# Re-staging of the GLA per-chunk work (intra-chunk scores, state update, chunk output, gated output) across the projection hook slots

A Trainium2 kernel in Tile, reviewed for correctness before it was run.

## The reference

~~~python
import math
import jax, jax.numpy as jnp
from jax import lax
import numpy as np
D_MODEL = 1024
BATCH = 1
SEQ = 1024
DEPTH = 1
N_MIXERS = 2
NORM_EPS = 1e-6
GLA_HEADS = 4
GLA_DK = D_MODEL // 2
GLA_DV = D_MODEL
GLA_DK_HEAD = GLA_DK // GLA_HEADS
GLA_DV_HEAD = GLA_DV // GLA_HEADS
GLA_RANK = 16
GLA_TAU = 16.0
GLA_CHUNK = 64
GLA_IN = 2 * GLA_DK + GLA_DV + GLA_RANK + GLA_DV
DSW_HEADS = 16
DSW_HEAD_DIM = D_MODEL // DSW_HEADS
DSW_WIDTH = DSW_HEADS * DSW_HEAD_DIM
DSW_GROUPS = ((128, 1), (512, 4), (2048, 16))
N_GROUPS = len(DSW_GROUPS)
DSW_IN = N_GROUPS * 3 * DSW_WIDTH + DSW_WIDTH
REL_BUCKETS = 32
REL_MAX_DIST = 2048
kernel_name = "hybrid_gla_dilated_swa_adaln"
def rmsnorm(x, g):
    x32 = x.astype(jnp.float32)
    y = x32 * lax.rsqrt(jnp.mean(x32 * x32, axis=-1, keepdims=True) + NORM_EPS)
    return y.astype(x.dtype) * g
def t5_causal_bucket(n):
    max_exact = REL_BUCKETS // 2
    nf = np.maximum(n, 1).astype(np.float32)
    large = max_exact + (np.log(nf / max_exact) / math.log(REL_MAX_DIST / max_exact)
                         * (REL_BUCKETS - max_exact)).astype(np.int32)
    large = np.minimum(large, REL_BUCKETS - 1)
    return np.where(n < max_exact, n, large).astype(np.int32)
def gla_mixer(h, w_in, w_alpha, b_alpha, norm_g, w_out):
    B, S, _ = h.shape
    H, dk, dv, C = GLA_HEADS, GLA_DK_HEAD, GLA_DV_HEAD, GLA_CHUNK
    nc = S // C
    proj = h @ w_in
    q, k, v, g_lr, r = jnp.split(
        proj, [GLA_DK, 2 * GLA_DK, 2 * GLA_DK + GLA_DV, 2 * GLA_DK + GLA_DV + GLA_RANK], axis=-1)
    log_a = jax.nn.log_sigmoid((g_lr @ w_alpha + b_alpha).astype(jnp.float32)) / GLA_TAU
    def chunks(t, d):
        return t.astype(jnp.float32).reshape(B, nc, C, H, d).transpose(0, 3, 1, 2, 4)
    q = chunks(q, dk) * (dk ** -0.5)
    k = chunks(k, dk)
    v = chunks(v, dv)
    b = jnp.cumsum(chunks(log_a, dk), axis=3)
    mid = b[:, :, :, C // 2:C // 2 + 1]
    a_intra = jnp.einsum('bhnid,bhnjd->bhnij', q * jnp.exp(b - mid), k * jnp.exp(mid - b))
    causal = jnp.tril(jnp.ones((C, C), dtype=bool))
    a_intra = jnp.where(causal, a_intra, 0.0)
    o = jnp.einsum('bhnij,bhnje->bhnie', a_intra, v)
    b_last = b[:, :, :, -1:]
    kv = jnp.einsum('bhnjd,bhnje->bhnde', k * jnp.exp(b_last - b), v)
    decay = jnp.exp(b_last[:, :, :, 0])
    def step(state, inp):
        dec, kv_n = inp
        return dec[..., None] * state + kv_n, state
    _, states = lax.scan(step, jnp.zeros((B, H, dk, dv), jnp.float32),
                         (decay.transpose(2, 0, 1, 3), kv.transpose(2, 0, 1, 3, 4)))
    o = o + jnp.einsum('bhnid,nbhde->bhnie', q * jnp.exp(b), states)
    o = o.transpose(0, 2, 3, 1, 4).reshape(B, S, H, dv)
    o = rmsnorm(o, norm_g)
    o = o.reshape(B, S, GLA_DV).astype(h.dtype) * jax.nn.silu(r)
    return o @ w_out
def dilated_group_attn(q, k, v, rel_bias, window, dil):
    B, S, H, Dh = q.shape
    span = window // dil
    L = S // dil
    nb = -(-L // span)
    Lp = nb * span
    def to_sub(t):
        t = t.reshape(B, L, dil, H, Dh).transpose(0, 2, 3, 1, 4)
        return jnp.pad(t, ((0, 0), (0, 0), (0, 0), (0, Lp - L), (0, 0)))
    def banded(t):
        tp = jnp.pad(to_sub(t), ((0, 0), (0, 0), (0, 0), (span, 0), (0, 0)))
        prev = tp[:, :, :, :Lp].reshape(B, dil, H, nb, span, Dh)
        cur = tp[:, :, :, span:].reshape(B, dil, H, nb, span, Dh)
        return jnp.concatenate([prev, cur], axis=-2)
    qs = to_sub(q).reshape(B, dil, H, nb, span, Dh)
    kb, vb = banded(k), banded(v)
    qi = np.arange(span)[:, None]
    kj = np.arange(2 * span)[None, :]
    steps = qi + span - kj
    in_window = (steps >= 0) & (steps <= span)
    bucket = t5_causal_bucket(np.clip(steps, 0, span) * dil)
    bias = rel_bias[bucket].transpose(2, 0, 1).astype(jnp.float32)
    first_block = (np.arange(nb) == 0)[:, None, None]
    mask = in_window[None] & (~first_block | (kj >= span)[None])
    logits = jnp.einsum('bdhnqe,bdhnke->bdhnqk', qs, kb).astype(jnp.float32) * (Dh ** -0.5)
    logits = jnp.where(mask, logits + bias[:, None], -jnp.inf)
    lse = jax.nn.logsumexp(logits, axis=-1)
    p = jnp.exp(logits - lse[..., None])
    o = jnp.einsum('bdhnqk,bdhnke->bdhnqe', p.astype(vb.dtype), vb)
    o = o.reshape(B, dil, H, Lp, Dh)[:, :, :, :L].transpose(0, 3, 1, 2, 4).reshape(B, S, H, Dh)
    lse = lse.reshape(B, dil, H, Lp)[:, :, :, :L].transpose(0, 3, 1, 2).reshape(B, S, H)
    return o, lse
def dilated_mixer(h, w_in, w_out, rel_bias):
    B, S, _ = h.shape
    proj = h @ w_in
    qkv = proj[..., :N_GROUPS * 3 * DSW_WIDTH].reshape(B, S, N_GROUPS, 3, DSW_HEADS, DSW_HEAD_DIM)
    gate = proj[..., N_GROUPS * 3 * DSW_WIDTH:]
    outs, lses = [], []
    for g, (window, dil) in enumerate(DSW_GROUPS):
        o, lse = dilated_group_attn(qkv[:, :, g, 0], qkv[:, :, g, 1], qkv[:, :, g, 2],
                                    rel_bias, window, dil)
        outs.append(o)
        lses.append(lse)
    w = jax.nn.softmax(jnp.stack(lses, axis=0), axis=0)
    o = jnp.sum(w[..., None] * jnp.stack(outs, axis=0).astype(jnp.float32), axis=0)
    o = o.reshape(B, S, DSW_WIDTH).astype(h.dtype) * jax.nn.silu(gate)
    return o @ w_out
def setup_inputs(seed: int = 0) -> dict:
    key = jax.random.key(seed)
    ks = jax.random.split(key, 16)
    n_gla = (DEPTH + N_MIXERS - 1) // N_MIXERS
    n_dsw = DEPTH // N_MIXERS
    nrm = jax.random.normal
    f32 = jnp.float32
    return {
        "x": nrm(ks[0], (BATCH, SEQ, D_MODEL), f32),
        "c": nrm(ks[1], (BATCH, D_MODEL), f32),
        "ada_w": nrm(ks[2], (DEPTH, D_MODEL, 3 * D_MODEL), f32) * D_MODEL ** -0.5,
        "ada_b": nrm(ks[3], (DEPTH, 3 * D_MODEL), f32) * 0.02,
        "norm_g": 1.0 + 0.05 * nrm(ks[4], (DEPTH, D_MODEL), f32),
        "gla_w_in": nrm(ks[5], (n_gla, D_MODEL, GLA_IN), f32) * D_MODEL ** -0.5,
        "gla_w_alpha": nrm(ks[6], (n_gla, GLA_RANK, GLA_DK), f32) * GLA_RANK ** -0.5,
        "gla_b_alpha": nrm(ks[7], (n_gla, GLA_DK), f32) * 0.1,
        "gla_norm_g": 1.0 + 0.05 * nrm(ks[8], (n_gla, GLA_DV_HEAD), f32),
        "gla_w_out": nrm(ks[9], (n_gla, GLA_DV, D_MODEL), f32) * GLA_DV ** -0.5,
        "dsw_w_in": nrm(ks[10], (n_dsw, D_MODEL, DSW_IN), f32) * D_MODEL ** -0.5,
        "dsw_w_out": nrm(ks[11], (n_dsw, DSW_WIDTH, D_MODEL), f32) * DSW_WIDTH ** -0.5,
        "rel_bias": nrm(ks[12], (REL_BUCKETS, DSW_HEADS), f32) * 0.5,
        "final_g": 1.0 + 0.05 * nrm(ks[13], (D_MODEL,), f32),
    }
def reference(x, c, ada_w, ada_b, norm_g, gla_w_in, gla_w_alpha, gla_b_alpha, gla_norm_g,
              gla_w_out, dsw_w_in, dsw_w_out, rel_bias, final_g):
    c_act = jax.nn.silu(c)
    for i in range(DEPTH):
        mod = c_act @ ada_w[i] + ada_b[i]
        shift, scale, gate = jnp.split(mod, 3, axis=-1)
        h = rmsnorm(x, norm_g[i]) * (1.0 + scale[:, None]) + shift[:, None]
        j = i // N_MIXERS
        if i % N_MIXERS == 0:
            y = gla_mixer(h, gla_w_in[j], gla_w_alpha[j], gla_b_alpha[j], gla_norm_g[j], gla_w_out[j])
        else:
            y = dilated_mixer(h, dsw_w_in[j], dsw_w_out[j], rel_bias)
        x = x + gate[:, None] * y
    return rmsnorm(x, final_g)
_drawn_inputs = setup_inputs
def setup_inputs(seed=0):
    import zlib
    import numpy as np
    out = dict(_drawn_inputs(seed))
    spreads = {}
    factors = {}
    for name, (base, spread) in spreads.items():
        noise = np.random.default_rng([zlib.crc32(name.encode()), seed]).standard_normal(out[name].shape)
        drawn = base * np.exp(spread * noise) if base else spread * noise
        out[name] = __import__('jax').numpy.asarray(drawn.astype(out[name].dtype))
    for name, factor in factors.items():
        out[name] = (out[name] * factor).astype(out[name].dtype)
    return out
~~~

## The kernel before

This version passed the check below.

~~~python
import math
import concourse.bass as bass
import concourse.tile as tile
from concourse import mybir
from concourse._compat import with_exitstack
F32 = mybir.dt.float32
F32R = mybir.dt.float32r
U8 = mybir.dt.uint8
AF = mybir.ActivationFunctionType
ALU = mybir.AluOpType
D = 1024
NT = 8
NH = 4
EPS = 1e-6
QS = 128 ** -0.5
LAG = 4
WARM = 8
TICK = 3.4133
SILU = "silu_and_others"
LNEXP = "natural_log_exp_and_others"
class Program:
    LAT = {"pe": 0.19, "act": 0.15, "dve": 0.13, "pool": 0.12, "sync": 0.95, "dma": 0.95}
    P = {"off": 8.0, "pad": 3.0}
    def __init__(self, nc):
        self.eng = {"pe": nc.tensor, "act": nc.scalar, "dve": nc.vector, "pool": nc.gpsimd, "sync": nc.sync}
        self.ops, self.acc, self.prev, self.last, self.dead = [], {}, {}, {}, set()
        self.pe_time = 0.0
        self.first_loads = True
    def engine(self, name):
        return _Engine(self, name)
    def tile(self, pool, tag, shape, dt, name):
        t = pool.tile(shape, dt, name=name, tag=tag)
        k = t.tensor.name
        self.prev[k] = self.last.get((id(pool), tag))
        self.last[id(pool), tag] = k
        self.acc[k] = []
        return t
    def region(self, ap):
        k = ap.tensor.name
        if k not in self.acc:
            return None
        (ps, n), free = ap.ap[0], ap.ap[1:]
        cols = 1
        for st, m in reversed(free):
            if st:
                cols = (1 << m) - 1 if (st, cols) == (1, 1) else sum(cols << (st * i) for i in range(m))
        return k, ap.offset // ps, ap.offset // ps + n, cols << (ap.offset % ps)
    def cost(self, e, m, out, ins, kw):
        n = 1
        for d in out.shape[1:]:
            n *= d
        psum = any(a.space == bass.MemoryType.PSUM for a in ins + [out])
        if m == "dma_start":
            return n * out.shape[0] * 4 / 360e3
        if e == "pe":
            if m == "transpose":
                return 0.11
            k = 1 if ins[0].dtype == F32R else 4
            return 0.003 + n * k / 2400 if n > 1 else 0.214
        if e == "act":
            return (0.05 if psum else 0.09) + n / 1200 + (0.1 if "accum_out" in kw else 0) + \
                (0.095 * sum(hasattr(kw.get(a, 0), "tensor") for a in ("scale", "bias")))
        if e == "dve":
            fast = m in ("tensor_copy", "tensor_scalar", "memset") and not psum
            return (0.13 if "scalar" in m else 0.068) + n * (0.52 if fast else 1.042) / 1000
        if m != "tensor_tensor":
            return 0.08 + n * 0.8 / 1000
        return 0.46 if kw.get("op") == ALU.pow else 0.11 + n * 2.1 / 1000
    def add(self, e, m, args, kw):
        aps = [a for a in list(args) + list(kw.values()) if hasattr(a, "tensor")]
        i = len(self.ops)
        out, ins = aps[0], aps[1:]
        op = dict(i=i, e=e, m=m, call=(args, kw), cost=self.cost(e, m, out, ins, kw), pred={}, pos=self.pe_time, rank=None)
        if m == "dma_start" and self.first_loads:
            op["rank"] = i - 1e6
        wr = [out] + ([kw["accum_out"]] if "accum_out" in kw else [])
        rd = [a for a in ins if not any(a is w for w in wr)]
        for w, group in ((True, wr), (False, rd)):
            for ap in group:
                r = self.region(ap)
                if r is None:
                    continue
                k = r[0]
                for j, jw, q in self.acc[k]:
                    if j == i:
                        continue
                    bank = ap.space == bass.MemoryType.PSUM and self.ops[j]["e"] != e
                    hit = (w or jw) and q[1] < r[2] and r[1] < q[2] and q[3] & r[3]
                    if bank or hit:
                        op["pred"][j] = True
                assert k not in self.dead, (k, m)
                if self.prev[k]:
                    self.dead.add(self.prev[k])
                    for j, _, _ in self.acc[self.prev[k]]:
                        op["pred"][j] = True
                self.acc[k].append((i, w, r))
        if e == "pe":
            self.pe_time += op["cost"]
        self.ops.append(op)
    def schedule(self):
        ops = self.ops
        succ = [[] for _ in ops]
        for o in ops:
            for j in o["pred"]:
                succ[j].append(o["i"])
        def lat(a, b):
            if a["m"] == "dma_start":
                return self.LAT["dma"]
            return 0.0 if a["e"] == "pe" and b["e"] == "pe" else self.LAT[a["e"]]
        for o in reversed(ops):
            lst = o["pos"] if o["e"] == "pe" else o["pos"] + self.P["off"]
            for j in succ[o["i"]]:
                lst = min(lst, ops[j]["lst"] - lat(o, ops[j]) - o["cost"])
            o["lst"], o["key"] = lst, lst if o["rank"] is None else o["rank"]
        left = [len(o["pred"]) for o in ops]
        ready = [0.0] * len(ops)
        avail = {e: [] for e in self.eng}
        free = {e: 0.7 for e in self.eng}
        free["pe"] = -9.0
        dma_free = ring = 0.0
        done = [0.0] * 8
        cols, table = {}, SILU
        for o in ops:
            if not left[o["i"]]:
                avail[o["e"]].append(o["i"])
        order = []
        ranked = [o["i"] for o in ops if o["rank"] is not None and o["e"] == "sync"]
        ranked = [-1] + ranked[::-1]
        while True:
            best = None
            for e, a in avail.items():
                a = [i for i in a if e != "sync" or ops[i]["rank"] is None or i == ranked[-1]]
                if a:
                    t = max(free[e], min(ready[i] for i in a))
                    if best is None or t < best[0]:
                        best = (t, e, a)
            if best is None:
                break
            t, e, a = best
            i = min((i for i in a if ready[i] <= t), key=lambda i: (ops[i]["key"], i))
            avail[e].remove(i)
            if i == ranked[-1]:
                ranked.pop()
            o = ops[i]
            if o["m"] == "dma_start":
                t = max(t, done[-8])
                ring = max(ring, t) + 0.475
                free[e] = ring if e == "sync" else t + 0.06
                dma_free = end = max(dma_free, ring + 0.65) + o["cost"]
                done.append(end + self.LAT["dma"])
            else:
                c = o["cost"]
                if e == "pe":
                    tick = int(t / TICK)
                    cols[tick] = cols.get(tick, 0) + c * 2400
                    if cols.get(tick - 1, 0) < 3072:
                        c *= 2
                if e == "act":
                    f = o["call"][0][2]
                    want = SILU if f == AF.Silu else LNEXP if f in (AF.Exp, AF.Ln) else table
                    o["load"] = want if want != table else None
                    c += 1.28 if want != table else 0
                    table = want
                free[e] = end = t + c
            o["t"] = t
            order.append(o)
            for j in succ[i]:
                ready[j] = max(ready[j], end + lat(o, ops[j]))
                left[j] -= 1
                if not left[j]:
                    avail[ops[j]["e"]].append(j)
        assert len(order) == len(ops)
        return order
    def issue(self):
        for o in self.schedule():
            if o.get("load"):
                self.eng["act"].preload_act_table_set(o["load"])
            getattr(self.eng[o["e"]], o["m"])(*o["call"][0], **o["call"][1])
class _Engine:
    def __init__(self, prog, name):
        self.prog, self.name = prog, name
    def __getattr__(self, m):
        return lambda *args, **kw: self.prog.add(self.name, m, args, kw)
@with_exitstack
def gla_block(ctx, tc, x, c, ada_w, ada_b, norm_g, w_in, w_alpha, b_alpha, gn_g, w_out, final_g, out):
    nc = tc.nc
    prog = Program(nc)
    pe, act, dve, pool, sync = (prog.engine(e) for e in ("pe", "act", "dve", "pool", "sync"))
    sb = ctx.enter_context(tc.tile_pool(name="sb", bufs=1))
    ps = ctx.enter_context(tc.tile_pool(name="ps", bufs=1, space=bass.MemoryType.PSUM))
    ctx.enter_context(tc.manual_schedule())
    cnt = [0]
    def T(tag, shape, dt=F32):
        cnt[0] += 1
        return prog.tile(sb, tag, shape, dt, f"{tag}_{cnt[0]}")
    def P(tag, shape=(128, 512)):
        cnt[0] += 1
        return prog.tile(ps, "p" + tag, list(shape), F32, f"p{tag}_{cnt[0]}")
    def f(ap):
        return ap.bitcast(F32)
    x, ada_w, ada_b, w_in, w_out = x[0], ada_w[0], ada_b[0], w_in[0], w_out[0]
    xt = x.rearrange("(t p) d -> t p d", p=128)
    ot = out[0].rearrange("(t p) d -> t p d", p=128)
    ada4 = ada_w.rearrange("(k p) (s c) -> p k s c", p=128, s=3)
    wink = w_in.rearrange("(k p) c -> k p c", p=128)
    winp = w_in.rearrange("(k p) c -> p k c", p=128)
    woutk = w_out.rearrange("(k p) c -> k p c", p=128)
    nc.scalar.preload_act_table_set(SILU)
    rows = T("rows", [32, 128])
    sync.dma_start(rows[0:8, :], c[0].rearrange("(a b) -> a b", b=128))
    act.dma_start(rows[8:16, :], norm_g[0].rearrange("(a b) -> a b", b=128))
    act.dma_start(rows[16:32, :], ada_b[0:2048].rearrange("(a b) -> a b", b=128))
    XS, ADA, WRAW = {}, {}, {}
    def load_x(t):
        XS[t] = T(f"x{t % 4}", [128, D])
        sync.dma_start(XS[t], xt[t])
    def load_ada(kt, j):
        a = T(f"qk{j + 2 * (kt % 2)}1", [128, 4, 2, 128])
        ADA[kt, j] = a
        for s in range(2):
            sync.dma_start(a[:, :, s, :], ada4[:, 4 * j:4 * j + 4, s, kt * 128:(kt + 1) * 128])
    def load_w(kt):
        for i in range(2):
            WRAW[kt, i] = T(f"raw{2 * (kt % 2) + i}", [128, 512])
            sync.dma_start(WRAW[kt, i], wink[kt, :, 512 * i:512 * i + 512])
    load_ada(0, 0)
    load_x(0)
    load_x(1)
    load_ada(0, 1)
    load_w(0)
    load_x(2)
    load_x(3)
    ident = T("ident", [128, 128])
    pool.memset(ident, 1.0)
    pool.affine_select(ident, ident, pattern=[[1, 128]], base=0, channel_multiplier=-1,
                       compare_op=ALU.is_equal, fill=0.0)
    ones = T("ones", [128, 128])
    dve.memset(ones, 1.0)
    mh = T("mh", [128, 4])
    dve.memset(mh, -0.5)
    cols = T("cols", [128, 32])
    cact = T("cact", [128, 8])
    bsc1 = T("bsc1", [128, 8])
    scol = T("scol", [128, 8])
    tcol = T("tcol", [128, 8])
    ss = T("ss", [128, 8])
    rst = T("rst", [128, 8])
    def small_cols():
        ptr = P("tr")
        pe.transpose(ptr[:, 0:32], rows, ident[:32, :32])
        dve.tensor_copy(cols, ptr[:, 0:32])
        act.activation(cact, cols[:, 0:8], AF.Silu)
        dve.tensor_scalar(bsc1, cols[:, 24:32], 1.0, None, op0=ALU.add)
    rows2 = T("D3", [6, 128])
    cols2 = T("cols2", [128, 6])
    gcol = cols2[:, 0:2]
    bcol = cols2[:, 2:6]
    def small_cols2():
        ptr = P("md")
        pe.transpose(ptr[:, 0:6], rows2, ident[:6, :6])
        dve.tensor_copy(cols2, ptr[:, 0:6])
    def rms_sq(t):
        jk = T("hl7" if t < 4 else "G", [128, D])
        act.activation(jk, XS[t], AF.Square, accum_out=ss[:, t:t + 1])
    def rms_sc(t):
        u = ss[:, t:t + 1]
        dve.tensor_scalar(u, u, 1.0 / D, EPS, op0=ALU.mult, op1=ALU.add)
        pool.tensor_tensor(rst[:, t:t + 1], u, mh[:, 0:1], op=ALU.pow)
        r = rst[:, t:t + 1]
        if t in (2, 3):
            dve.tensor_scalar(XS[t][:, 0:128], XS[t][:, 0:128], r, None, op0=ALU.mult)
            act.activation(XS[t][:, 128:D], XS[t][:, 128:D], AF.Copy, scale=r)
        else:
            dve.tensor_scalar(XS[t], XS[t], r, None, op0=ALU.mult)
    ACC = {}
    KPE = {0: 4}
    def mod_acc(kt, j):
        if j == 0:
            ACC[kt] = [T(n, [128, 256]) for n in (("Sf0", "rs"), ("Sf1", "v4"))[kt % 2]]
        k0 = KPE.get(kt, 0)
        for kk in range(max(k0, 4 * j), 4 * j + 4):
            a = ADA[kt, j][:, kk % 4].rearrange("p s c -> p (s c)")
            acc = ACC[kt][kk % 2]
            if kk < k0 + 2:
                dve.tensor_scalar(acc, a, cact[:, kk:kk + 1], None, op0=ALU.mult)
            else:
                dve.scalar_tensor_tensor(acc, a, cact[:, kk:kk + 1], acc, op0=ALU.mult, op1=ALU.add)
        if j == 1 and not k0:
            dve.tensor_tensor(ACC[kt][0], ACC[kt][0], ACC[kt][1], op=ALU.add)
    def mod_mm(kt):
        pm = P("md")
        acc, k0 = ACC[kt], KPE.get(kt, 0)
        for kk in range(k0):
            for s in range(2):
                pe.matmul(pm[:, s:s + 1], ADA[kt, 0][:, kk, s, :], cact[:, kk:kk + 1],
                          start=kk == s == 0, stop=False)
        for i in range(2 if k0 else 1):
            for s in range(2):
                pe.matmul(pm[:, s:s + 1], acc[i][:, 128 * s:128 * s + 128], ones[:, 0:1],
                          start=k0 == i == s == 0, stop=s == 1 and (i == 1 or not k0))
        dve.tensor_tensor(tcol[:, kt:kt + 1], pm[:, 0:1], cols[:, 16 + kt:17 + kt], op=ALU.add)
        dve.scalar_tensor_tensor(scol[:, kt:kt + 1], pm[:, 1:2], bsc1[:, kt:kt + 1],
                                 cols[:, 8 + kt:9 + kt], op0=ALU.add, op1=ALU.mult)
    HH, HL = {}, {}
    HP = {}
    def h_tr(kt, half, bank, part=(0, 4)):
        p = HP[kt, half, part[0]] = P(bank)
        for i in range(*part):
            pe.transpose(p[:, i * 128:(i + 1) * 128], XS[4 * half + i][:, kt * 128:(kt + 1) * 128], ident)
    def h_hi(kt, half, part=(0, 4)):
        if half == part[0] == 0:
            HH[kt] = T(f"hh{kt}", [128, D], F32R)
            HL[kt] = T(f"hl{kt}", [128, D], F32R)
        sc, sh = scol[:, kt:kt + 1], tcol[:, kt:kt + 1]
        c0, c1 = 128 * part[0], 128 * part[1]
        p = HP[kt, half, part[0]][:, c0:c1]
        t = HP[kt, half, part[0], "t"] = T(f"Shl{(kt + part[0] // 2) % 2}", [128, 512])[:, c0:c1]
        act.activation(HH[kt][:, 512 * half + c0:512 * half + c1], p, AF.Identity, scale=sc, bias=sh)
        act.activation(t, p, AF.Identity, scale=sc, bias=sh)
    def h_lo(kt, half, part=(0, 4)):
        hs = slice(512 * half + 128 * part[0], 512 * half + 128 * part[1])
        dve.tensor_tensor(HL[kt][:, hs], HP[kt, half, part[0], "t"], f(HH[kt][:, hs]), op=ALU.subtract)
    def h_tile(kt, half, bank):
        h_tr(kt, half, bank)
        h_hi(kt, half)
        h_lo(kt, half)
    WH, WL = {}, {}
    def w_split(kt):
        WH[kt] = T(f"wa{2 * kt}", [128, D], F32R)
        WL[kt] = T(f"wa{2 * kt + 1}", [128, D], F32R)
        for i in range(2):
            cs = slice(512 * i, 512 * i + 512)
            act.activation(WH[kt][:, cs], WRAW[kt, i], AF.Copy)
            pool.tensor_tensor(WL[kt][:, cs], WRAW[kt, i], f(WH[kt][:, cs]), op=ALU.subtract)
    PAIRS = ((0, 0), (0, 1), (1, 0))
    def proj_pass(p, kt, half, m, j):
        hs = slice(512 * half, 512 * half + 512)
        w = (WH, WL, WH)[j][kt]
        h = (HH, HH, HL)[j][kt]
        pe.matmul(p, w[:, m * 128:(m + 1) * 128], h[:, hs],
                  start=(kt == 0 and j == 0), stop=(kt == 7 and j == 2))
    QK = {}
    def evac_qk(p, m, half, eng):
        h, isk = m % 4, m // 4
        if (h, half) not in QK:
            QK[h, half] = T(f"qk{h}{half}", [128, 2, 512])
        dst = QK[h, half][:, isk, :]
        if eng == "a":
            act.activation(dst, p, AF.Copy, scale=1.0 if isk else QS)
        elif isk:
            dve.tensor_copy(dst, p)
        else:
            dve.tensor_scalar(dst, p, QS, None, op0=ALU.mult)
    WG = T("wg", [128, 8, 128], F32R)
    WA = T("WA", [128, 512], F32R)
    gw = T("ATf0", [128, 8, 16])
    zz = T("ATf1", [128, 128])
    war = T("qk30", [128, 512])
    def gate_w_load():
        sync.dma_start(rows2[0:2, :], gn_g[0].rearrange("(a b) -> a b", b=128))
        sync.dma_start(rows2[2:6, :], b_alpha[0].rearrange("(a b) -> a b", b=128))
        pool.memset(zz, 0.0)
        pool.memset(war, 0.0)
        sync.dma_start(gw, winp[:, :, 2048:2064])
        for q0 in (0, 32, 64, 96):
            sync.dma_start(war[q0:q0 + 16, :], w_alpha[0])
    def gate_w_conv():
        dve.tensor_copy(WG, zz.rearrange("p (o m) -> p o m", o=1).to_broadcast([128, 8, 128]))
        act.activation(WA, war, AF.Copy)
        for q0 in (0, 32, 96):
            act.activation(WG[:, :, q0:q0 + 16], gw, AF.Copy)
        dve.tensor_tensor(WG[:, :, 64:80], gw, f(WG[:, :, 0:16]), op=ALU.subtract)
        dve.tensor_tensor(WA[32:64, :], war[32:64, :], f(WA[32:64, :]), op=ALU.subtract)
    LO, HI = (0, 2), (2, 4)
    for t in range(4):
        rms_sq(t)
        if t == 0:
            small_cols()
        rms_sc(t)
    mod_acc(0, 0)
    mod_acc(0, 1)
    mod_mm(0)
    h_tr(0, 0, "tr", LO)
    h_hi(0, 0, LO)
    h_lo(0, 0, LO)
    h_tr(0, 0, "md", HI)
    h_hi(0, 0, HI)
    h_lo(0, 0, HI)
    load_ada(1, 0)
    load_ada(1, 1)
    load_w(1)
    w_split(0)
    mod_acc(1, 0)
    mod_acc(1, 1)
    warm = P("m5")
    for _ in range(WARM):
        pe.transpose(warm[:, 0:128], XS[1][:, 0:128], ident)
    M6 = [0, 4, 1, 5, 2, 6]
    mp = {m: P(f"m{i}") for i, m in enumerate(M6)}
    for kt in range(8):
        prog.pe_time += prog.P["pad"]
        if kt < 6:
            load_ada(kt + 2, 0)
            load_ada(kt + 2, 1)
            load_w(kt + 2)
        if kt == 0:
            for half in range(2):
                hs = slice(256 * half, 256 * half + 256)
                for j in range(3):
                    for m in M6:
                        pe.matmul(mp[m][:, hs], (WH, WL, WH)[j][0][:, m * 128:(m + 1) * 128],
                                  (HH, HH, HL)[j][0][:, hs], start=half == j == 0, stop=False)
                prog.pe_time += 2.0
        for j in range(3):
            for m in M6:
                if kt > 0:
                    proj_pass(mp[m], kt, 0, m, j)
            if kt < 7 and j == 0:
                mod_mm(kt + 1)
                h_tr(kt + 1, 0, "tr")
                w_split(kt + 1)
                h_hi(kt + 1, 0)
                h_lo(kt + 1, 0)
                if kt < 6:
                    mod_acc(kt + 2, 0)
                    mod_acc(kt + 2, 1)
    gate_w_load()
    small_cols2()
    gate_w_conv()
    for t in range(4, 8):
        load_x(t)
    prog.first_loads = False
    for i, m in enumerate(M6):
        evac_qk(mp[m], m, 0, "ad"[i % 2])
    for t in range(4, 8):
        rms_sq(t)
        rms_sc(t)
    G = T("G", [128, D], F32R)
    def g_mm(half, bank):
        p = P(bank)
        hs = slice(512 * half, 512 * half + 512)
        for kt in range(8):
            pe.matmul(p, WG[:, kt, :], HH[kt][:, hs], start=kt == 0, stop=False)
            pe.matmul(p, WG[:, kt, :], HL[kt][:, hs], start=False, stop=kt == 7)
        act.activation(G[:, hs], p, AF.Copy)
        dve.tensor_tensor(G[96:128, hs], p[96:128, :], f(G[96:128, hs]), op=ALU.subtract)
    for i, m in enumerate((3, 7)):
        p = P(f"m{i}")
        for kt in range(8):
            for j in range(3):
                proj_pass(p, kt, 0, m, j)
            if 8 * i + kt >= 5 and kt % 2 == 1:
                k1 = (8 * i + kt - 5) // 2
                h_tile(k1, 1, ("tr", "m4")[k1 % 2])
        evac_qk(p, m, 0, "ad"[i])
    h_tile(6, 1, "tr")
    g_mm(0, "md")
    h_tile(7, 1, "m4")
    RING = ["x0", "x1", "x2", "x3", "wa0", "wa1", "wa2", "wa3"]
    WP, WPR = {}, {}
    def load_piece(b, kt, slot=None):
        if slot is None:
            r = T(f"raw{kt % 4}", [128, 512])
        else:
            if kt % 2 == 0:
                WPR[slot] = T(slot, [128, 2, 512])
            r = WPR[slot][:, kt % 2, :]
        WPR[b, kt] = r
        if b < 4:
            sync.dma_start(r[:, 0:256], wink[kt, :, 1024 + 256 * b:1280 + 256 * b])
            sync.dma_start(r[:, 256:512], wink[kt, :, 2064 + 256 * b:2320 + 256 * b])
        else:
            sync.dma_start(r, woutk[kt, :, 512 * (b - 4):512 * (b - 4) + 512])
    def scale_piece(b, kt):
        r = WPR[b, kt]
        dve.scalar_tensor_tensor(r, r, gcol[:, kt % 2:kt % 2 + 1],
                                 GB[:, 512 * (b - 4):512 * (b - 4) + 512], op0=ALU.mult, op1=ALU.mult)
    def conv_piece(b, kt):
        w = T(RING[kt], [128, 2, 512], F32R)
        WP[b, kt] = w
        r = WPR[b, kt]
        act.activation(w[:, 0, :], r, AF.Copy)
        eng = pool if kt in (2, 4, 6) else dve
        eng.tensor_tensor(w[:, 1, :], r, f(w[:, 0, :]), op=ALU.subtract)
    p3, p7 = P("m2"), P("m3")
    for kt in range(8):
        for j in range(3):
            proj_pass(p3, kt, 1, 3, j)
            proj_pass(p7, kt, 1, 7, j)
    evac_qk(p3, 3, 1, "a")
    evac_qk(p7, 7, 1, "d")
    for kt in range(4):
        load_piece(0, kt)
    for kt in range(4):
        conv_piece(0, kt)
        load_piece(0, kt + 4)
    g_mm(1, "md")
    mp = {m: P(b) for b, m in zip(("m0", "m1", "m4", "m5", "tr", "md"), M6)}
    for kt in range(8):
        for j in range(3):
            for m in M6:
                proj_pass(mp[m], kt, 1, m, j)
        if kt in (1, 2):
            conv_piece(0, 2 * kt + 2)
            conv_piece(0, 2 * kt + 3)
    for i, m in enumerate(M6):
        evac_qk(mp[m], m, 1, "ad"[i % 2])
    rs = T("rs", [128, 256])
    pool.memset(rs, 1.0)
    for s in range(2):
        pool.memset(rs[:, 128 * s:128 * s + 1], 0.0)
    mask = T("mask", [128, 128], U8)
    mf = T("D3", [128, 128])
    pool.memset(mf, 1.0)
    pool.affine_select(mf, mf, pattern=[[1, 128]], base=0, channel_multiplier=-1,
                       compare_op=ALU.is_ge, fill=0.0)
    dve.tensor_copy(mask, mf)
    ATF = [T(f"ATf{i}", [128, 128]) for i in range(2)]
    for i in range(2):
        pool.memset(ATF[i], 0.0)
    ET = T("wa14", [128, 4, 256])
    KT = T("wa15", [128, 2, 2, 256], F32R)
    XF = T("wa7", [128, D])
    XH = [T(f"wa{8 + i}", [128, D], F32R) for i in range(2)]
    XL = [T(f"wa{10 + i}", [128, D], F32R) for i in range(2)]
    VT = [T(f"wa{4 + i}", [128, 2, 2, 256], F32R) for i in range(2)]
    VT = [VT[i // 2][:, i % 2] for i in range(4)] + [T("v4", [128, 2, 256], F32R)]
    SF = [T(f"Sf{i}", [128, 256]) for i in range(2)]
    dec = T("dec", [128, 32])
    oss = T("oss", [128, 32])
    ors = T("ors", [128, 32])
    OG, X, SHL, KD = {}, {}, {}, {}
    def c4(ap):
        return ap.rearrange("p (c i) -> p c i", i=64)
    def e_head(u):
        h, half, o = u // 4, (u % 4) // 2, 256 * (u % 2)
        pz = P("tr")
        ts = slice(256 * (u % 4), 256 * (u % 4) + 256)
        pe.matmul(pz[:, :256], WA[:, 128 * h:128 * h + 128], G[:, ts], start=True, stop=True)
        t1, t2 = ET[:, 0, :], ET[:, 1, :]
        dve.tensor_scalar(t2, pz[:, :256], bcol[:, h:h + 1], 0.0, op0=ALU.add, op1=ALU.min)
        act.activation(t1, pz[:, :256], AF.Abs, bias=bcol[:, h:h + 1])
        act.activation(t1, t1, AF.Exp, scale=-1.0)
        act.activation(t1, t1, AF.Ln, bias=1.0)
    def e_scan(u):
        t1, t2, B, D1 = (ET[:, i, :] for i in range(4))
        dve.tensor_tensor(t2, t2, t1, op=ALU.subtract)
        dve.tensor_tensor_scan(B, rs, t2, 0.0, op0=ALU.mult, op1=ALU.add)
        B4 = c4(B)
        dve.tensor_tensor(c4(D1), B4, B4[:, :, 32:33].to_broadcast([128, 4, 64]), op=ALU.subtract)
        Xf = XF
        Q = Xf[:, 0:384].rearrange("p (s i) -> p s i", s=2)
        B2 = B.rearrange("p (s i) -> p s i", s=2)
        dve.tensor_tensor(Q[:, :, 64:128], B2[:, :, 64:128], B2[:, :, 32:33].to_broadcast([128, 2, 64]),
                          op=ALU.subtract)
        kd = T("D3", [128, 256])
        KD[u] = kd
        pool.tensor_tensor(kd.rearrange("p (s i) -> p s i", s=2),
                           B2[:, :, 127:128].to_broadcast([128, 2, 128]), B2, op=ALU.subtract)
    def e_exp(u):
        B, D1 = ET[:, 2, :], ET[:, 3, :]
        Xf, kd = XF, KD[u]
        Q = Xf[:, 0:384].rearrange("p (s i) -> p s i", s=2)
        q4 = Xf[:, 0:384].rearrange("p (s a i) -> p s a i", s=2, a=3)
        B2 = B.rearrange("p (s i) -> p s i", s=2)
        act.activation(Xf[:, 640:896], B, AF.Exp, scale=1 / 16)
        act.activation(q4[:, :, 0:3:2, :], D1.rearrange("p (s a i) -> p s a i", s=2, a=2), AF.Exp, scale=1 / 16)
        act.activation(Q[:, :, 64:128], Q[:, :, 64:128], AF.Exp, scale=1 / 16)
        act.activation(Xf[:, 384:640], D1, AF.Exp, scale=-1 / 16)
        act.activation(kd, kd, AF.Exp, scale=1 / 16)
        act.activation(dec[:, 2 * u:2 * u + 2], B2[:, :, 127], AF.Exp, scale=1 / 16)
    def e_mul(u):
        h, half, o = u // 4, (u % 4) // 2, 256 * (u % 2)
        q = QK[h, half][:, 0, o:o + 256]
        k = QK[h, half][:, 1, o:o + 256]
        Xf, kd = XF, KD[u]
        Q = Xf[:, 0:384].rearrange("p (s i) -> p s i", s=2)
        q2 = q.rearrange("p (s i) -> p s i", s=2)
        dve.tensor_tensor(kd, kd, k, op=ALU.mult)
        dve.tensor_tensor(Xf[:, 640:896], Xf[:, 640:896], q, op=ALU.mult)
        dve.tensor_tensor(Q[:, :, 0:128], Q[:, :, 0:128], q2, op=ALU.mult)
        dve.tensor_tensor(Q[:, :, 128:192], Q[:, :, 128:192], q2[:, :, 64:128], op=ALU.mult)
        dve.tensor_tensor(Xf[:, 384:640], Xf[:, 384:640], k, op=ALU.mult)
    def e_split(u):
        xh, xl = XH[u % 2][:, 0:896], XL[u % 2][:, 0:896]
        act.activation(xh, XF[:, 0:896], AF.Copy)
        pool.tensor_tensor(xl, XF[:, 0:896], f(xh), op=ALU.subtract)
        X[u] = (xh, xl)
    def e_kt(u):
        p = P("md")
        for s in range(2):
            pe.transpose(p[:, 128 * s:128 * s + 128], KD[u][:, 128 * s:128 * s + 128], ident)
        kt = KT[:, u % 2]
        act.activation(kt[:, 0, :], p[:, :256], AF.Copy)
        dve.tensor_tensor(kt[:, 1, :], p[:, :256], f(kt[:, 0, :]), op=ALU.subtract)
    def mm3(p, a, b, first=True, last=True):
        for j, (i0, i1) in enumerate(PAIRS):
            pe.matmul(p, a[i0], b[i1], start=first and j == 0, stop=last and j == 2)
    ATH, PO = {}, {}
    def gla_at(n):
        u, s = n // 2, n % 2
        p = P("m0")
        mm3(p[:, 0:192], [a[:, 384 + 128 * s:512 + 128 * s] for a in X[u]],
            [a[:, 192 * s:192 * s + 192] for a in X[u]])
        at = ATF[n % 2]
        dve.copy_predicated(at[0:64, :], mask[0:64, :], p[0:64, 0:128])
        dve.copy_predicated(at[64:128, 64:128], mask[64:128, 64:128], p[64:128, 128:192])
        ah, al = XH[n % 2][:, 896:1024], XL[n % 2][:, 896:1024]
        ATH[n] = (ah, al)
        dve.tensor_copy(ah, at)
        dve.tensor_tensor(al, at, f(ah), op=ALU.subtract)
    def vt(n):
        v = VT[n % 5]
        return [v[:, 0, :], v[:, 1, :]]
    def gla_kv(n):
        if n % 8 == 7:
            return
        u, s = n // 2, n % 2
        p = P("m1")
        kt = KT[:, u % 2]
        mm3(p[:, :256], [kt[:, i, 128 * s:128 * s + 128] for i in range(2)], vt(n))
        sf, so = SF[(n + 1) % 2], SF[n % 2]
        if n % 8 == 0:
            dve.tensor_copy(sf, p[:, :256])
        else:
            dve.scalar_tensor_tensor(sf, so, dec[:, n:n + 1], p[:, :256], op0=ALU.mult, op1=ALU.add)
        sh = T(f"Shl{n % 2}", [128, 2, 256], F32R)
        SHL[n + 1] = sh
        act.activation(sh[:, 0, :], sf, AF.Copy)
        pool.tensor_tensor(sh[:, 1, :], sf, f(sh[:, 0, :]), op=ALU.subtract)
    def gla_o(n):
        u, s = n // 2, n % 2
        p = P(("m4", "m5")[n % 2])
        PO[n] = p
        inter = n % 8 != 0
        if inter:
            mm3(p[:, :256], [X[u][i][:, 640 + 128 * s:768 + 128 * s] for i in range(2)],
                [SHL[n][:, i, :] for i in range(2)], last=False)
        mm3(p[:, :256], ATH[n], vt(n), first=not inter)
        act.activation(p[:, 256:512], p[:, :256], AF.Square, accum_out=oss[:, n:n + 1])
        dve.tensor_scalar(oss[:, n:n + 1], oss[:, n:n + 1], 1.0 / 256, EPS, op0=ALU.mult, op1=ALU.add)
        pool.tensor_tensor(ors[:, n:n + 1], oss[:, n:n + 1], mh[:, 0:1], op=ALU.pow)
    def gla_og(n):
        og = OG[n // 4][:, n % 4, :]
        dve.scalar_tensor_tensor(og, PO[n][:, :256], ors[:, n:n + 1], og, op0=ALU.mult, op1=ALU.mult)
    def og_tag(b):
        return f"wa{12 + b}" if b < 2 else f"qk{b // 2 - 1}{b % 2}"
    VB = ["m2", "m3"]
    def vr_evac(n, p):
        if n % 4 == 0:
            OG[n // 4] = T(og_tag(n // 4), [128, 4, 256])
        v = VT[n % 5]
        act.activation(v[:, 0, :], p[:, 0:256], AF.Copy)
        dve.tensor_tensor(v[:, 1, :], p[:, 0:256], f(v[:, 0, :]), op=ALU.subtract)
        act.activation(OG[n // 4][:, n % 4, :], p[:, 256:512], AF.Copy)
    def silu(b):
        o = OG[b].rearrange("p a e -> p (a e)")
        act.activation(o, o, AF.Silu)
    GB = T("wg", [128, D])
    GA = {}
    def gate_init():
        pool.memset(GB, 0.0)
        sync.dma_start(GB[0:1, :], ada_b[2048:3072].rearrange("(o d) -> o d", o=1))
    def gate_load(i):
        GA[i] = T(f"raw{i % 4}", [128, 512])
        kk, j = i // 2, i % 2
        sync.dma_start(GA[i], ada_w[kk * 128:(kk + 1) * 128, 2048 + 512 * j:2560 + 512 * j])
    def gate_acc(i):
        kk, j = i // 2, i % 2
        g = GB[:, 512 * j:512 * j + 512]
        dve.scalar_tensor_tensor(g, GA[i], cact[:, kk:kk + 1], g, op0=ALU.mult, op1=ALU.add)
    def gate_bc(i):
        p = P("tr")
        pe.matmul(p, ones, GB[:, 512 * i:512 * i + 512], start=True, stop=True)
        dve.tensor_copy(GB[:, 512 * i:512 * i + 512], p)
    OT = {}
    def o_tr(t):
        oh = T(f"hh{t}", [128, 8, 128], F32R)
        ol = T(f"hl{t}", [128, 8, 128], F32R)
        OT[t] = (oh, ol)
        for g in range(2):
            p = P(("tr", "md")[g])
            for i in range(4):
                e = 4 * g + i
                src = OG[(e // 2) * 2 + t // 4][:, t % 4, 128 * (e % 2):128 * (e % 2) + 128]
                pe.transpose(p[:, 128 * i:128 * i + 128], src, ident)
            hi = oh[:, 4 * g:4 * g + 4, :].rearrange("p a b -> p (a b)")
            lo = ol[:, 4 * g:4 * g + 4, :].rearrange("p a b -> p (a b)")
            act.activation(hi, p, AF.Copy)
            dve.tensor_tensor(lo, p, f(hi), op=ALU.subtract)
    XRT = ["qk30", "G", "qk31", "wa7", "wa4", "wa5", "wa14", "wa8"]
    XR, FS = {}, {}
    def load_xr(t):
        XR[t] = T(XRT[t], [128, D])
        sync.dma_start(XR[t], xt[t])
    def hooks(s):
        H = {}
        def at(k, fn, *a):
            H.setdefault(k, []).append((fn, a))
        n = s - LAG
        u = (s - 2) // 2
        b, t = s // 8, s % 8
        if t == 0 and 1 <= b < 6:
            for k in (6, 7):
                at(k - 6, conv_piece, b, k)
        if s % 4 == 1 and 5 <= s <= 33:
            at(4 if s < 33 else 0, silu, s // 4 - 1)
        if 0 <= u < 16:
            if s % 2 == 0:
                at(0, e_head, u)
                at(3, e_scan, u)
                at(4, e_exp, u)
                at(6, e_mul, u)
            else:
                at(0, e_split, u)
                at(3, e_kt, u)
        if 0 <= n < 32:
            at(1, gla_at, n)
            at(2, gla_kv, n)
            at(5, gla_o, n)
        if 0 <= n - 1 < 32:
            at(7, gla_og, n - 1)
        if b < 5:
            x45, x67 = (f"qk{b}0", "wa6") if b < 4 else ("wa10", "wa11")
            if t == (2 if b >= 3 else 5):
                for k in range(4):
                    at(5, load_piece, b + 1, k)
            if (b, t) == (4, 4) or b < 4 and t == (2 if b == 3 else 5):
                for k in (6, 7):
                    at(5 if b < 4 else 0, load_piece, b + 1, k, x67)
            if t == 6:
                for k in (4, 5):
                    at(0, load_piece, b + 1, k, x45)
            if t == 7:
                for k in range(6):
                    at(k + 2, conv_piece, b + 1, k)
            if b >= 3:
                if 3 <= t < 6:
                    at(2, scale_piece, b + 1, (0, 2, 6)[t - 3])
                    at(5, scale_piece, b + 1, (1, 3, 7)[t - 3])
                if t == 6:
                    at(5, scale_piece, b + 1, 4)
                if t == 7:
                    at(0, scale_piece, b + 1, 5)
        if s < 5:
            for i in range(4):
                if s > 0:
                    at(i, gate_acc, 4 * (s - 1) + i)
                if s < 4:
                    at(4, gate_load, 4 * s + i)
            if s == 0:
                at(0, gate_init)
        if s == 5:
            at(0, gate_bc, 0)
        if s == 7:
            at(0, gate_bc, 1)
        if s >= 31 and s < 39:
            at(4 if s == 31 else 1, o_tr, s - 31)
        if s >= 32 and s < 40:
            at(4, load_xr, s - 32)
        return H
    def run_hooks(H, k):
        for fn, a in H.get(k, ()):
            fn(*a)
    for s in range(32):
        H = hooks(s)
        t = s % 8
        p = P(VB[s % 2])
        for kt in range(8):
            w = WP[s // 8, kt]
            for j, (hi, wi) in enumerate(PAIRS):
                h = (HH, HL)[hi][kt]
                pe.matmul(p, h[:, 128 * t:128 * t + 128], w[:, wi, :],
                          start=(kt == 0 and j == 0), stop=(kt == 7 and j == 2))
            run_hooks(H, kt)
        vr_evac(s, p)
    fg = None
    for s in range(32, 48):
        H = hooks(s)
        a, t = (s - 32) // 8, s % 8
        if a == 0:
            FS[t] = T(f"fs{t}", [128, 4])
        fss = FS[t]
        def finish(p, c0, c1, i):
            dve.tensor_tensor(xr[:, c0:c1], p, xr[:, c0:c1], op=ALU.add)
            act.activation(p, xr[:, c0:c1], AF.Square, accum_out=fss[:, i:i + 1])
        parts = [(0, 512)] if s < 47 else [(0, 256), (256, 512)]
        for i, (c0, c1) in enumerate(parts):
            p = P(VB[s % 2] if s < 47 else ("m0", "m1")[i])[:, 0:c1 - c0]
            for kt in range(8):
                w = WP[4 + a, kt]
                mm_o = OT[t]
                for j, (oi, wi) in enumerate(PAIRS):
                    pe.matmul(p, mm_o[oi][:, kt, :], w[:, wi, c0:c1],
                              start=(kt == 0 and j == 0), stop=(kt == 7 and j == 2))
                run_hooks(H, kt)
            xr = XR[t]
            finish(p, 512 * a + c0, 512 * a + c1, a + i)
            if a == 0:
                dve.tensor_scalar(fss[:, 0:1], fss[:, 0:1], D * EPS, None, op0=ALU.add)
            else:
                dve.tensor_tensor(fss[:, 0:1], fss[:, 0:1], fss[:, a + i:a + i + 1], op=ALU.add)
                if s == 47:
                    cs = slice(0 if i == 0 else 512 + c0, 512 + c1)
                    dve.tensor_tensor(xr[:, cs], xr[:, cs], fg[:, cs], op=ALU.mult)
        if s == 36:
            fg = T("wa9", [128, D])
            sync.dma_start(fg, bass.AP(tensor=final_g.tensor, offset=final_g.offset, ap=[[0, 128], [1, D]]))
            dve.tensor_scalar(fg, fg, D ** 0.5, None, op0=ALU.mult)
        if a == 1:
            r = fss[:, 3:4]
            pool.tensor_tensor(r, fss[:, 0:1], mh[:, 0:1], op=ALU.pow)
            if s < 47:
                dve.scalar_tensor_tensor(xr, xr, r, fg, op0=ALU.mult, op1=ALU.mult)
                sync.dma_start(ot[t], xr)
            else:
                dve.tensor_scalar(xr[:, 0:640], xr[:, 0:640], r, None, op0=ALU.mult)
                sync.dma_start(ot[t][:, 0:640], xr[:, 0:640])
                act.activation(xr[:, 640:D], xr[:, 640:D], AF.Copy, scale=r)
                sync.dma_start(ot[t][:, 640:D], xr[:, 640:D])
    prog.issue()
_INS = ["x", "c", "ada_w", "ada_b", "norm_g", "gla_w_in", "gla_w_alpha", "gla_b_alpha", "gla_norm_g",
        "gla_w_out", "final_g"]
def kernel(**inputs):
    import numpy as np
    import concourse.bacc as bacc
    from concourse.bass_utils import run_bass_kernel_spmd as run
    nc = bacc.Bacc("TRN2", target_bir_lowering=False, num_devices=1)
    arrays, args = {}, []
    for n in _INS:
        a = np.ascontiguousarray(inputs[n])
        arrays["in_" + n] = a
        args.append(nc.dram_tensor("in_" + n, a.shape, mybir.dt.from_np(a.dtype), kind="ExternalInput").ap())
    o = nc.dram_tensor("out_0", (1, 1024, 1024), F32, kind="ExternalOutput").ap()
    with tile.TileContext(nc) as tc:
        gla_block(tc, *args, o)
    r = run(nc, [arrays], core_ids=[0])
    return r.results[0]["out_0"]
~~~

## The change

The change spreads the recurrent GLA work more evenly between the v/r projection matmuls. The output of chunk n-1 is taken at the start of the next step, once its scores and state have had time to be split into high and low parts. Its gated write follows three slots later, and the scores and state update of chunk n move to slots 2 and 5. The PE then waits less on the ACT, DVE and Pool splits that feed `gla_o`.

~~~diff
--- before.py
+++ after.py
@@ -713,14 +713,14 @@
                 at(6, e_mul, u)
             else:
                 at(0, e_split, u)
                 at(3, e_kt, u)
+        if 0 <= n - 1 < 32:
+            at(0, gla_o, n - 1)
+            at(3, gla_og, n - 1)
         if 0 <= n < 32:
-            at(1, gla_at, n)
-            at(2, gla_kv, n)
-            at(5, gla_o, n)
-        if 0 <= n - 1 < 32:
-            at(7, gla_og, n - 1)
+            at(2, gla_at, n)
+            at(5, gla_kv, n)
         if b < 5:
             x45, x67 = (f"qk{b}0", "wa6") if b < 4 else ("wa10", "wa11")
             if t == (2 if b >= 3 else 5):
                 for k in range(4):
~~~

## The check

The check is the build for the chip, then a run in the instruction-level simulator with its race detector on. The run must end, and the outputs must be finite and agree with the reference within bounds. The ways it can end:

A. it passes
B. a data race: two accesses to the same memory (SBUF, PSUM or DRAM) that nothing orders, a PSUM bank conflict among them
C. a semaphore race: a wait that different increments can meet, or an increment or clear that is not ordered with a wait and can change what the wait sees
D. deadlock or hang: instructions wait on each other for ever, whether the build finds the cycle, the simulator stops, or the run times out
E. NaN or inf turns up in an output or on the way
F. wrong values: finite, but they differ from the reference by more than the check allows
G. a read of memory that was never written or still holds another tile's data, or an access out of bounds
H. the build refuses the kernel: no space, an operand or instruction that the hardware rules do not allow, or a check of the builder such as low-precision accumulation
I. the chip stops the program with an error

## The review, before the run

`Program.add` derives every dependency from the order in which the code adds operations, and `schedule` only reorders within those edges. The question is therefore whether the new program order is still the right dataflow. With n = s - 4, step s now runs `gla_o(s-5)` at slot 0, `gla_at(s-4)` at 2, `gla_og(s-5)` at 3 and `gla_kv(s-4)` at 5.

**OG, the gate buffer (least trusted).** Three writers update it in place.
- `vr_evac(n)` puts raw r in `OG[n // 4][:, n % 4, :]`.
- `silu(b)` applies Silu to the whole of `OG[b]`.
- `gla_og(n)` multiplies the slice by the normalised output.

The last two do not commute. `at(4 if s < 33 else 0, silu, s // 4 - 1)` places `silu(b)` at s = 4b+5, slot 4 for b = 0..6. `gla_og(m)` runs at s = m+5. For m = 4b that is the same step.

Before the change `gla_og` stood at slot 7, after Silu. Now `at(3, gla_og, n - 1)` stands at slot 3, before it. At s = 5, `gla_og(0)` computes o·ors·r from raw r, then `silu(0)` overwrites that with silu(o·ors·r). The same happens at s = 9, 13, 17, 21, 25 and 29, for chunks 4, 8, 12, 16, 20 and 24. Only b = 7 is right, because at s = 33 Silu is at slot 0. The other three chunks of each group come after Silu and are right.

The overlap test in `add` turns this order into a hard edge, so the scheduler cannot restore the old one. No race is left for a detector either.

**Size of the error.** Chunks 4b are token tiles 0 and 4. Tile 0 is wrong in all four heads and tile 4 in heads 0 to 2. For normalised o = -1, r = 1 the reference gives -0.731 and this gives silu(-1) = -0.269. For o = 2, r = 1 it is 1.462 against 1.762. Gate entries are around 0.6 in size, so after `w_out` the affected rows are off by tenths against outputs near 1. The hi/lo float32r splits do nothing for that.

**Checked and found safe.**
- SHL: `gla_o(n-1)` at slot 0 reads tag `Shl{n%2}`, and `gla_kv(n)` reallocates that tag at slot 5. The `dead` assertion does not fire. The n%8 == 7 skip is consistent too: SHL[7] is read at s = 12 slot 0, before `gla_kv(8)`.
- VT: `gla_o(s-5)` reads `VT[s % 5]` at slot 0, and `vr_evac(s)` rewrites it only after slot 7.
- XH/XL columns 0:896: chunk 2u+1 is read at s = 2u+6, and `e_split(u+2)` writes at s = 2u+7.
- ATH columns 896:1024: `gla_o(n-1)` uses parity n-1, `gla_at(n)` writes parity n.
- KT: `e_kt(u)` at s = 2u+3 precedes the kv reads at s = 2u+4 and 2u+5; its slot is rewritten at 2u+7.
- PSUM m4/m5: `gla_o` and `gla_og` of one chunk stay in one step, and the next user of that bank is two steps later. m0, m1, tr, md, m2 and m3 keep their users.
- Tail: `gla_o(31)` now runs at s = 36 slot 0. It uses wa9, wa11 and wa4. `load_piece(5, 6, "wa11")` is also at slot 0 but is appended later; `load_xr(4)` on wa4 is at slot 4; `fg` on wa9 comes after the hooks. All are legal.
- `o_tr(t)` at s = 31+t follows `gla_og(24+t)` at s = 29+t.
- Shapes, dtypes and accumulation flags are untouched. Everything read has been written, and Silu of a finite product is finite.

The build and the run should complete with finite but wrong rows.

Chances: A 3%, B 1%, C 0.5%, D 1%, E 0.5%, F 92%, G 0.5%, H 1%, I 0.5%.

Forecast: F.

## The result

The version gave wrong values.

~~~text
output 0 (1, 1024, 1024): relative error 1.963e-01 (under 2e-2 is asked for); farthest at (0, 81, 587): 0.9644758105278015 for -2.80643892288208
~~~

## Why

**The fault.** Three operations write the gate buffer `OG`. `vr_evac(n)` stores raw r in `OG[n // 4][:, n % 4, :]`. `silu(b)` replaces all four slices of `OG[b]` by their Silu. `gla_og(n)` multiplies one slice by the normalised chunk output. The reference needs o · silu(r), so `silu` must come before `gla_og`.

`silu(b)` is placed by `at(4 if s < 33 else 0, silu, s // 4 - 1)` under `if s % 4 == 1 and 5 <= s <= 33`. It therefore runs at s = 4b+5, in slot 4 for b = 0 to 6 and in slot 0 for b = 7.

The changed line `at(3, gla_og, n - 1)`, with `n = s - LAG` and `LAG = 4`, runs `gla_og(s-5)`. At s = 4b+5 that is chunk 4b, the first slice of the same `OG[b]`. `run_hooks(H, kt)` goes through the slots in ascending order, so `gla_og(4b)` comes first and `silu(b)` second. The old slot was 7, after Silu.

The steps hit are s = 5, 9, 13, 17, 21, 25 and 29, for chunks 0, 4, 8, 12, 16, 20 and 24. Their slices end as silu(o·r). Chunk 28 at s = 33 is right, because Silu is in slot 0 there. Chunks 4b+1 to 4b+3 come in later steps and are right.

**From there to the message.** Chunk n is head n // 8 and token tile n % 8. The wrong slices are tile 0 in all four heads and tile 4 in heads 0 to 2. `o_tr(t)` carries only tile t into its output rows, and the final norm works per row. The recurrent state is updated in `gla_kv`, which never reads `OG`. The damage should thus stay in rows 0–127 and 512–639. The reported worst element, (0, 81, 587), is in row 81, inside tile 0.

**Why nothing else objects.** `Program.add` makes an edge from every overlapping write in the order of the calls. The in-place `act.activation(o, o, AF.Silu)` overlaps the slice that `gla_og` wrote, so the wrong order becomes a hard dependency. The scheduler keeps it, the accesses are ordered, and all values are written and finite.

**Repair (not run).** No repair is shown. The smallest is to move the gated write behind Silu, for example `at(5, gla_og, n - 1)`. Slot 4 would also do, since `hooks` appends `silu` to that slot first. Another way is to put every `silu` in slot 0, where it is appended ahead of `gla_o`. Either restores the required order and so cures the cause.

`at(0, gla_o, n - 1)`, `at(2, gla_at, n)` and `at(5, gla_kv, n)` need no change by reading. `gla_o(n-1)` reads tag `Shl{n%2}` before `gla_kv(n)` takes it again in slot 5, and `VT[s % 5]` before `vr_evac(s)` rewrites it after slot 7.

**Not settled.** Only one element and one total error are shown. There is no error per tile and no run with `gla_og` alone moved back. That the other moved lines add no error rests on reading them.

## On a chip

Yes: a chip would give the same wrong rows, because the order `gla_og` then `silu` is fixed by the dependencies the kernel itself builds and no timing could undo it. This rests on the code; no chip run is shown.

## The review in hindsight

The review was right in both cause and letter. The deciding step was to list the three writers of `OG`, state that "The last two do not commute", and then put both on one scale of step and slot: `silu(b)` at s = 4b+5 slot 4, `gla_og(4b)` at s = 4b+5 slot 3.

It also saw that the exception `4 if s < 33 else 0` makes only b = 7 right. It argued from the overlap test in `add` that the wrong order becomes a hard edge, which ruled out a race and left finite wrong values. Its prediction that tile 0 is wrong in all four heads agrees with the reported worst row, 81.

The buffer-by-buffer checks of `Shl`, `VT`, `XH`/`XL`, `KT` and the tail hold when recounted, so they rightly drew little weight away from F.

## What to carry to other kernels

When operations are moved between slots of a hand-laid schedule, list every in-place writer of each buffer they touch and compare step and slot of each pair, including those whose lines the change does not show. Where dependencies are derived from call order, a swapped pair of in-place updates becomes a legal dependency, so neither scheduler nor race detector will object, and a run shows it as wrong values. Check the phase at which a periodic hook (here every fourth step) meets a per-step hook on the same data, since the fault may hit only those trips.
